# A change to a kernel

A Trainium2 kernel in raw Bass. Each change is traced through the code before it is run; then its result is given, and at the end why.

## The inputs

From the reference program:

~~~python
D_MODEL = 1024
BATCH = 1
SEQ = 512
DEPTH = 2
HEAD_DIM = 64
RET_HEADS = 8
DIL_HEADS = 8
SB_HEADS = D_MODEL // HEAD_DIM
RET_WIDTH = RET_HEADS * HEAD_DIM
DIL_WIDTH = DIL_HEADS * HEAD_DIM
SB_WIDTH = SB_HEADS * HEAD_DIM
HYB_IN = 4 * RET_WIDTH + 3 * DIL_WIDTH
D_FF = 2816
BLOCK = 128
RET_CHUNK = 128
RET_ROPE_THETA = 10000.0
ROPE_THETA = 500000.0
ROPE_DIM = HEAD_DIM // 4
DILATED_PATTERNS = ((128, 1), (512, 4), (2048, 16))
NORM_EPS = 1e-6
GN_EPS = 1e-5
N_EVEN = (DEPTH + 1) // 2
N_ODD = DEPTH // 2
MIX_WIDTH = D_MODEL
POOL_WIDTH = D_MODEL // 2
POOL_WINDOWS = (2, 4, 8, 16)
POOL_GROUPS = len(POOL_WINDOWS)
POOL_GC = POOL_WIDTH // POOL_GROUPS
NSA_HEADS = (MIX_WIDTH - POOL_WIDTH) // HEAD_DIM
KV_GROUPS = 2
HEADS_PER_GROUP = NSA_HEADS // KV_GROUPS
N_BRANCH = 3
CMP_LEN = 32
CMP_STRIDE = 16
SEL_LEN = 64
SEL_TOPN = 16
WINDOW = 512
Q_BLOCK = 128
D_FF_2 = 4 * D_MODEL
ROPE_THETA_2 = 10000.0
EPS = 1e-6
NEG = -1e30
FORCED_SCORE = 1e4
def setup_inputs(seed=0):
    out = dict(first_inputs(seed))
    for name, value in second_inputs(seed + 1).items():
        if name != "x":
            out[name + "_2"] = value
    return out
def setup_inputs(seed=0):
    import zlib
    import numpy as np
    out = dict(_drawn_inputs(seed))
    spreads = {}
    factors = {'ffn1_norm': 3.903,
     'ffn2_norm': 5.185,
     'ret_gn': 6.666,
     'final_norm': 2.67,
     'b_mod_2': 2.736,
     'norm1_2': 6.794,
     'q_norm_2': 8.0,
     'k_norm_2': 8.0}
    for name, (base, spread) in spreads.items():
        noise = np.random.default_rng([zlib.crc32(name.encode()), seed]).standard_normal(out[name].shape)
        drawn = base * np.exp(spread * noise) if base else spread * noise
        out[name] = __import__('jax').numpy.asarray(drawn.astype(out[name].dtype))
    for name, factor in factors.items():
        out[name] = (out[name] * factor).astype(out[name].dtype)
    return out
~~~

## The kernel

This version passes the check below. Parts that the changes do not touch are left out, as marked.

~~~python
from contextlib import ExitStack
import numpy as np
import concourse.bass as bass
from concourse import mybir
P = 128
SEQ = 512
D = 1024
KC = D // P
TB = SEQ // P
HD = 64
DEPTH = 2
D_FF = 2816
D_FF_2 = 4096
RET_W = 512
SLAB = 2048
FF_CHUNKS = D_FF // P
FF2_HALF = D_FF_2 // P // 2
N_CMP, CMP_LEN, CMP_STRIDE = 31, 32, 16
# ... lines 19 to 49 left out
        self.slab = 0
        self.proj = 0
# ... lines 52 to 62 left out
        self.late_split = None
# ... lines 64 to 66 left out
        self.rope = 0
# ... lines 68 to 79 left out
        self.mid = None
        self.soon = None
# ... lines 82 to 95 left out
def hybrid_stack_kernel(nc, A, out, stop=None):
    def slab_cols(w, c0, c1):
        return ("cols", w, c0, c1)
    phases = []
# ... lines 100 to 106 left out
    for l in range(L):
        ffn(3 * l, wslice("ffn1_w_in", l), wslice("ffn1_w_out", l))
        phases.append(("norm", 3 * l + 1, None, None))
        if l % 2 == 0:
# ... lines 111 to 120 left out
            phases.append(("projT", w, [1792], 18, None))
            turn(6, 7, of=of)
            phases.append(("projV", w, [1024, 1280], 0))
            phases.append(("retention", w, [2048, 2304, 2560]))
            phases.append(("group_norm", 0))
# ... lines 126 to 136 stand in the diff
            phases.append(("projT", w, [0, 256, 1024], 8, HD ** -0.5))
            phases.append(("projV", w, [2048, 2304], 0))
            phases.append(("projT", w, [1280], 14, None))
            phases.append(("stick", 0, w, [512, 768, 2560, 2816, 1536, 1792]))
            phases.append(("stick", 1, A["sb_w_out"][0]))
# ... lines 142 to 163 left out
            phases.append(("outp", wslice("w_ff2_2", l), half * FF2_HALF, FF2_HALF // 2, ("mod", l, 5), "act"))
    if stop is not None:
# ... lines 166 to 172 stand in the diff
    with ExitStack() as ctx:
        place = [16512]
# ... lines 175 to 185 left out
        w_hi = sb("w_hi", [P, 2, SLAB], F32R)
        w_lo = sb("w_lo", [P, 2, SLAB], F32R)
        h_at = place[0]
        h_hi = sb("h_hi", [P, KC, SEQ], F32R)
        h_lo_at = place[0]
        h_lo = sb("h_lo", [P, KC, SEQ], F32R)
# ... lines 192 to 197 left out
        nbuf = sb("nbuf", [P, 2, SEQ])
        rstd = sb("rstd", [P, SEQ])
        m_in = sb("m_in", [P, 2, D])
# ... lines 201 to 208 left out
        rcol = sb("rcol", [P, TB])
        r_both = small[:, 32:32 + TB]
        scr = sb("scr", [P, 12, SEQ], F32, at=scr_at)
        p_bufs = sb("p_bufs", [P, 4, SEQ], F32, at=h_at)
        h_lo_f32 = sb("h_lo_f32", [P, 4 * SEQ], F32, at=h_lo_at)
        pT = [sb("pT_even", [P, 13 * P], F32, at=h_lo_at), scr[:, 8:12].rearrange("p a t -> p (a t)")[:, 0:13 * P]]
        hn_s = sb("hn_s", [P, 3, 16])
        hn_r = act[:, 4:6].rearrange("p a t -> p (a t)").rearrange("p (w d) -> p w d", d=HD)
        gn_r = scr[:, 0:2].rearrange("p a t -> p (a t)").rearrange("p (w d) -> p w d", d=HD)
# ... lines 218 to 226 left out
        ps = ctx.enter_context(nc.psum_tensor("ps", [P, 8, SEQ], F32))
# ... lines 228 to 235 left out
        for name in [
            "in_loaded", "first_loaded", "first_hi", "first_lo", "zeroed", "consts_loaded", "bank_done", "bcast_done", "gate_normed", "norm_chain", "x_final", "w_hi_done",
# ... lines 238 to 244 stand in the diff
            "gate_sig", "cm_w", "cm_kp", "cm_h", "cm_act", "cm_o", "cm_k", "kd_copy", "cb_s", "cb_sm",
            "cb_sub", "cb_exp", "cb_t", "cb_pt", "cb_mix", "cb_o", "cb_w", "cb_y", "nh_mm", "nh_t", "nh_v", "oq_hi", "oq_lo", "oq_mm", "oq_x", "mod_silu", "mod_mul", "mod_add", "mod_red",
            "mod_row", "mod_col", "mod_bias", "gmod_one", "gmod_done", "stored", "dve_chain", "act_chain",
# ... lines 248 to 252 left out
        X_PARTS = (0, 2, 5, KC)
        sem_mod_even, sem_mod_odd = sem("mod_loaded_even"), sem("mod_loaded_odd")
        block = ctx.enter_context(nc.Block())
        def load_slab(sp, i, e, fill):
            if not isinstance(i, int) or i >= 2:
                sp.wait_ge(s["w_lo_done"], i - 1)
            for dst, src in fill(raw[:, e % 2]):
                sp.dma_start(dst, src).then_inc(w_loaded[e % 2], 16)
# ... lines 261 to 265 left out
        def split_lo(eng, i, e):
# ... lines 267 to 269 left out
        def part_hi(eng, i, part, parts):
            if part == 0:
                eng.wait_ge(w_loaded[i % 2], i * 16 + (32 - 16 * (i % 2)))
                eng.wait_ge(s["slab_used"], i - 1)
            cols = slice(part * SLAB // parts, (part + 1) * SLAB // parts)
            ins = eng.copy(w_hi[:, i % 2, cols], raw[:, i % 2, cols])
            if part == parts - 1:
                ins.then_inc(s["w_hi_done"], 1)
        def part_lo(eng, i, part, parts):
            if part == 0:
                eng.wait_ge(s["w_hi_done"], i + 1)
            cols = slice(part * SLAB // parts, (part + 1) * SLAB // parts)
            ins = eng.tensor_tensor(w_lo[:, i % 2, cols], raw[:, i % 2, cols], w_hi[:, i % 2, cols].bitcast(F32), ALU.subtract)
            if part == parts - 1:
                ins.then_inc(s["w_lo_done"], 1)
# ... lines 285 to 294 left out
        THREE = ((0, 0), (0, 1), (1, 0))
        def proj_piece_T(pe, e, bank, piece, inc, soon=None):
# ... lines 297 to 377 left out
        def pe_proj(pe, c, n, kind):
# ... lines 379 to 386 left out
            def step(j, e):
# ... lines 388 to 392 left out
                if kind == "G":
                    wbuf, hbuf = (w_hi, w_lo), (h_hi, h_lo)
# ... lines 395 to 398 left out
                    mm.then_inc(s["slab_used"], 1)
# ... lines 400 to 409 left out
                wbuf, hbuf = (w_hi, w_lo), (h_hi, h_lo)
                for t in range(TB):
                    o = ps[:, bank + t // 2, (t % 2) * 256:(t % 2) * 256 + width]
                    for k in range(KC):
                        for m, (a, b) in enumerate(THREE):
                            mm = pe.matmul(o, hbuf[b][:, k, t * P:(t + 1) * P],
                                           wbuf[a][:, (s0 + e) % 2, k * 256:k * 256 + width],
                                           start=(k == 0 and m == 0), stop=(k == KC - 1 and m == 2))
# ... lines 418 to 430 stand in the diff
            c.slab += n
            c.proj += n
        def dense_T(pe, c, n):
            for _ in range(n):
                pe.wait_ge(s["w_lo_done"], c.slab + 1)
                pe.wait_ge(s["evac_act"], c.proj - 1)
                pe.wait_ge(s["evac_dve"], c.proj - 1)
                bank = 4 + 2 * (c.proj % 2)
                wbuf, hbuf = (w_hi, w_lo), (h_hi, h_lo)
                for piece in range(2):
                    for k in range(KC):
                        at = k * 256 + piece * P
                        for m, (a, b) in enumerate(THREE):
                            mm = pe.matmul(ps[:, bank + piece], wbuf[a][:, c.slab % 2, at:at + P], hbuf[b][:, k],
                                           start=(k == 0 and m == 0), stop=(k == KC - 1 and m == 2))
                            if piece == 1 and k == KC - 1 and m == 2:
                                mm.then_inc(s["slab_used"], 1)
# ... lines 448 to 450 left out
        def pe_next_half(pe, c):
            wbuf, hbuf = (w_hi, w_lo), (h_hi, h_lo)
# ... lines 453 to 482 left out
        def advance(fill, n):
            for _ in range(n):
                next(fill, None)
        def pe_out_half(pe, c, banks=(2, 3)):
            nb = len(banks)
            wbuf, hbuf = (w_hi, w_lo), (h_hi, h_lo)
            for d in range(KC):
                if d % 4 == 0:
                    pe.wait_ge(s["w_lo_done"], c.slab + 1)
# ... lines 492 to 495 left out
                for k in range(4):
                    at = k * SEQ + (d % 4) * P
                    for m, (a, b) in enumerate(THREE):
                        mm = pe.matmul(ps[:, banks[d % nb]], wbuf[a][:, c.slab % 2, at:at + P], hbuf[b][:, 4 + k],
                                       start=(k == 0 and m == 0), stop=(k == 3 and m == 2))
                        if k == 3 and m == 2:
                            mm.then_inc(s["slab_used" if d % 4 == 3 else "oq_mm"], 1)
# ... lines 503 to 508 stand in the diff
            return lo + (12 * d + 11) // per
        def pe_outp(pe, c, n, after="act"):
            s0, r0 = c.slab, c.outp
            wbuf, abuf = (w_hi, w_lo), (a_hi, a_lo)
# ... lines 513 to 519 left out
            def begin(j):
                pe.wait_ge(s["w_lo_done"], j + (s0 + 1))
# ... lines 522 to 570 left out
        def beside_proj(eng, c, n, last, step_work, split, a_split=None):
# ... lines 572 to 591 left out
        def a_split_hi(eng, c, j, e, ahead=0):
# ... lines 593 to 598 left out
        def a_split_lo(eng, c, j, e, ahead=0):
# ... lines 600 to 630 left out
        def pe_rope(pe, c, xs, rot):
            for i, (x, o) in enumerate(xs):
                n = c.rope + i
                if n >= 2:
                    pe.wait_ge(s["rope_sin"], n - 1)
                pe.matmul(o, C(rot), x, start=True, stop=True).then_inc(s["rope_rot"], 1)
            c.rope += len(xs)
        def dve_rope(eng, c, xs, cos, sin, tmp):
            for i, (x, o) in enumerate(xs):
                n, width = c.rope + i, x.shape[-1]
                deep = tmp.shape[1] == 4
                xc, xs_ = tmp[:, n % 2 if deep else 0, 0:width], tmp[:, 2 + n % 2 if deep else 1, 0:width]
                if n and not deep:
                    eng.wait_ge(s["rope_done"], n)
                eng.tensor_tensor(xc, x, C(cos, 0, width), ALU.mult).then_inc(s["rope_cos"], 1)
                eng.wait_ge(s["rope_rot"], n + 1)
                eng.tensor_tensor(xs_, o, C(sin, 0, width), ALU.mult).then_inc(s["rope_sin"], 1)
                eng.wait_ge(s["rope_cos"], n + 1)
                eng.wait_ge(s["rope_sin"], n + 1)
                eng.tensor_tensor(x, xc, xs_, ALU.add).then_inc(s["rope_done"], 1)
            c.rope += len(xs)
        def hn_width(x):
            return [(b, min(P, x.shape[-1] - b * P)) for b in range((x.shape[-1] + P - 1) // P)]
        def pe_hn_sum(pe, c, sqs, col):
            c.hnsq += len(sqs)
            pe.wait_ge(s["hn_sq"], c.hnsq)
            for j, x in enumerate(sqs):
                for b, m in hn_width(x):
                    at = col + 8 * j + 2 * b
                    mm = pe.matmul(ps[0:m, 3, at:at + 2], x[:, b * P:b * P + m], C("head_cols"), start=True, stop=True)
            mm.then_inc(s["hn_sum"], 1)
# ... lines 662 to 665 left out
        def dve_hn_factor(eng, c, m, w, col, upto=None, eps=EPS):
# ... lines 667 to 678 left out
        def pe_hn_bcast(pe, c, x, o, r, j):
            for b, m in hn_width(x):
                at = 8 * j + 2 * b
                mm = pe.transpose(o[:, b * P:b * P + m], r[0:m, at:at + 2].rearrange("p h d -> p (h d)"),
                                  C("ident")[0:m, 0:m])
            mm.then_inc(s["hn_bcast"], 1)
        def dve_hn_scale(eng, c, x, o, gain):
            c.hn += 1
            eng.wait_ge(s["hn_bcast"], c.hn)
            eng.scalar_tensor_tensor(x, x, gain, o, ALU.mult, ALU.mult).then_inc(s["hn_done"], 1)
        def qk_rows(h):
            return slice((h % 2) * HD, (h % 2) * HD + HD)
        def att_unit(spec, i):
# ... lines 692 to 698 stand in the diff
            return small[:, 8 + 8 * (ag % 2):16 + 8 * (ag % 2)]
        p_rec = small[:, 24:32].rearrange("p (i o) -> p i o", o=2)
        def rec_wide(c):
            return scr[:, 2 * (1 - c.outp % 2)].rearrange("p (i o d) -> p i o d", o=2, d=HD)
        def o_bank(ag):
# ... lines 704 to 710 stand in the diff
            for i in range(-1, n + 1):
                if i + 1 < n:
                    hp, br, I = att_unit(spec, i + 1)
                    a = c.att + i + 1
                    pe.wait_ge(s["att_max"], 2 * a)
                    for o in range(2):
                        h = 2 * hp + o
                        pe.matmul(ps[:, o, 0:(I + 1) * P], spec["q"](h)[:, I * P:(I + 1) * P],
                                  spec["k"](br, h)[:, 0:(I + 1) * P], start=True, stop=True).then_inc(s["att_s"], 1)
                if i >= 1 and i % 4 == 0:
# ... lines 721 to 723 left out
                    for I in range(TB):
                        mm = pe.transpose(ps[:, r_bank(ag), I * P:(I + 1) * P],
                                          rec_wide(c)[:, I].rearrange("p o d -> p (o d)"), C("ident"))
# ... lines 727 to 734 stand in the diff
                    hp, br, I = att_unit(spec, i - 1)
                    a, ag = c.att + i - 1, c.attg + (i - 1) // 4
                    pe.wait_ge(s["att_pt"], 2 * (a + 1))
                    if I == 3:
# ... lines 739 to 745 stand in the diff
                    I = att_unit(spec, i)[2]
                    a = c.att + i
                    pe.wait_ge(s["att_exp"], 2 * (a + 1))
                    for o in range(2):
                        for b in range(I + 1):
# ... lines 751 to 756 left out
        def act_attention(eng, c, spec, hook):
# ... lines 758 to 761 left out
            for i in range(-1, n + 1):
                if i + 1 < n:
                    I = att_unit(spec, i + 1)[2]
# ... lines 765 to 767 left out
                    for o in range(2):
                        eng.wait_ge(s["att_max"], 2 * a + o + 1)
                        p = p_buf(a, o, (I + 1) * P)
                        eng.activation(p, p, ACT.Exp, bias=p_top(a)[:, o:o + 1], scale=-1.0,
                                       accum_out=p_den(ag)[:, 2 * I + o:2 * I + o + 1]).then_inc(s["att_exp"], 1)
                if 0 <= i < n:
                    I = att_unit(spec, i)[2]
                    a = c.att + i
                    eng.wait_ge(s["att_o"], a)
# ... lines 777 to 783 stand in the diff
                if i >= 0 and i % 4 == 3:
                    ag = c.attg + i // 4
                    eng.wait_ge(s["att_r"], ag + 1)
                    eng.copy(nbuf[:, ag % 2], ps[:, r_bank(ag)]).then_inc(s["att_rc"], 1)
# ... lines 788 to 797 left out
        def dve_attention(eng, c, spec, hook, gain):
            n = 4 * len(spec["pairs"])
            n_mm = c.oq // 4 * 3
            for i in range(n + 2):
                hook(i)
                if i < n:
                    I = att_unit(spec, i)[2]
                    W = (I + 1) * P
# ... lines 806 to 860 left out
        def link(eng, ins, also=None):
# ... lines 862 to 868 left out
        def _(sp):
            c = Cursor()
            def rows(w):
                return w.rearrange("(k p) n -> p k n", p=P)
# ... lines 873 to 896 left out
            for pi, ph in enumerate(phases):
                if ph[0] == "proj":
                    kind, w, off = ph[2][0]
                    def fill(dst, j):
                        d3 = dst.rearrange("p (k n) -> p k n", n=256)
# ... lines 902 to 907 left out
                elif ph[0] == "outp":
                    w, c0, n = ph[1:4]
                    def fill(dst, j):
# ... lines 911 to 915 left out
                elif ph[0] in ("projT", "projV", "retention") or ph[:2] == ("stick", 0):
                    for col in ph[3] if ph[0] == "stick" else ph[2]:
                        def fill(dst, j):
                            d3 = dst.rearrange("p (k n) -> p k n", n=256)
                            return [(d3[:, a * 4:a * 4 + 4, :], rows(ph[2] if ph[0] == "stick" else ph[1])[:, a * 4:a * 4 + 4, col:col + 256])
# ... lines 921 to 931 stand in the diff
                    for col in (0, SEQ):
                        def fill(dst, j):
                            d3 = dst.rearrange("p (k n) -> p k n", n=SEQ)
                            return [(d3[:, a * 2:a * 2 + 2, :], rows(w_out)[:, a * 2:a * 2 + 2, col:col + SEQ])
                                    for a in range(2)]
                        load(1, fill)
                elif ph[0] == "projG":
                    def fill(dst, j):
                        d3 = dst.rearrange("p (k n) -> p k n", n=256)
# ... lines 941 to 943 left out
                elif ph[0] == "rope" and not decays_asked:
                    decays_asked = True
                    sp.wait_ge(s["x_ready"], KC * sum(q[0] == "outp" for q in phases[:pi]))
                    sp.dma_start(scr[:, 0:8], A["decays"].rearrange("h p t -> p h t")).then_inc(s["dec_loaded"], 16)
# ... lines 948 to 966 left out
        dil_spec = {
            "pairs": [(hp, 0) for hp in range(4)], "y": 16, "mask": "mask_dil", "gate": None, "fill": (8, 12), "parts": 2,
            "q": lambda h: act[qk_rows(h), DIL_AT[h // 2]],
            "k": lambda br, h: act[qk_rows(h), DIL_AT[4 + h // 2]],
            "v": lambda br, h, b: ret_v[:, b, h * HD:(h + 1) * HD],
        }
# ... lines 973 to 985 left out
        def slab_rope(c, j):
            bank = 4 + 2 * ((c.proj - 1) % 2)
            return [(act[:, 8 + j + 4 * a], ps[:, bank + a]) for a in range(2)]
# ... lines 989 to 993 left out
        rope_tmp = scr[:, 8:12]
# ... lines 995 to 1030 left out
        def evac_projection(ph, i, bank, mine):
            src = ps[:, bank + mine]
            if ph[0] == "retention":
                return act[:, 8 + i + 4 * mine], src
            if ph[0] == "projT":
                return act[:, ph[3] + 2 * i + mine], src
            src = src.rearrange("p (a n) -> p a n", a=2)
            two = slice(2 * mine, 2 * mine + 2)
            if ph[2][0] == 1536:
                return nsa_v[:, two], src
            v = ret_v if ph[2][0] in (1024, 3072, 3328) else head_v
            i += ph[3]
            return v[:, two, 256 * i:256 * i + 256], src
        STEPS = ("rope", "group_norm", "turn", "nsa_pre", "nsa")
        def beside_projection(eng, c, ph, last, split, mine, name, next_ph=None, only=None):
            for i in range(len(ph[2])) if only is None else [only]:
                eng.wait_ge(s["slab_used"], c.slab + 1)
                bank = 4 + 2 * (c.proj % 2)
                if split is None:
                    pass
                elif mine == 0 or i < len(ph[2]) - 1 or next_ph not in STEPS:
                    split(eng, c.slab + 2, c.slab)
                else:
                    c.late_split = lambda n=c.slab: split(eng, n + 2, n)
                if ph[0] == "projG":
                    if mine == 0:
                        eng.copy(gates_T, ps[0:24, bank]).then_inc(s[name], 1)
                    else:
                        eng.wait_ge(s[name], c.proj)
                        eng.sem_inc(s[name], 1)
                elif not c.deferred:
                    dst, src = evac_projection(ph, i, bank, mine)
                    (eng.copy if mine == 0 else eng.tensor_copy)(dst, src).then_inc(s[name], 1)
                elif ph[0] in ("projT", "retention") and mine == 1:
                    eng.wait_ge(s["rstd_done"], c.norm)
                    for piece in range(2):
                        dst, src = evac_projection(ph, i, bank, piece)
                        scale = ph[4] if ph[0] == "projT" and ph[4] is not None and i < 2 else 1.0
                        ins = eng.scalar_tensor_tensor(dst, src, scale, rstd[:, :], ALU.mult, ALU.mult)
                    ins.then_inc(s[name], 1)
                elif ph[0] == "projV" and mine == 0:
                    eng.wait_ge(s["rstd_done"], c.norm)
                    for b in range(TB):
                        dst, src = evac_projection(ph, i, bank, b // 2)
                        ins = eng.mul(dst[:, b % 2], src[:, b % 2], rcol[:, b:b + 1])
                    ins.then_inc(s[name], 1)
                else:
                    if c.proj:
                        eng.wait_ge(s[name], c.proj)
                    eng.sem_inc(s[name], 1)
                c.slab += 1
                c.proj += 1
# ... lines 1083 to 1086 left out
        def _(pe):
# ... lines 1088 to 1092 left out
            for ph in phases:
# ... lines 1094 to 1126 left out
                elif ph[0] == "rope":
                    pe.wait_ge(s["evac_dve"], c.proj - 1)
                    pe_rope(pe, c, rope_xs(c, ph[1]), ph[2])
                elif ph[0] == "turn":
                    def mid(xs=last_turn(c), n=c.proj):
                        pe.wait_ge(s["evac_dve"], n)
                        pe_rope(pe, c, xs, "rot_dil")
                    c.mid = mid
                elif ph[0] == "retention":
                    projected = c.proj
                    pe.wait_ge(s["rope_done"], c.rope)
                    fill = dense_T(pe, c, len(ph[2]))
                    for i in range(17):
                        if i < 16:
                            pair, J = i // 4, i % 4
                            for o in range(2):
                                if i:
                                    pe.wait_ge(s["ret_p"], 2 * i - 1 + o)
# ... lines 1145 to 1156 stand in the diff
                                pe.wait_ge(s["evac_act"], projected)
                                pe.wait_ge(s["evac_dve"], projected)
                            if J == 0 and pair >= 2:
                                pe.wait_ge(s["ret_copy"], pair - 1)
                            for o in range(2):
                                h = 2 * pair + o
                                pe.wait_ge(s["ret_p"], 2 * i - 1 + o)
                                pe.matmul(ps[qk_rows(o), pair % 2, J * P:], ret_v[:, J, h * HD:(h + 1) * HD],
                                          scr[:, 8 + 2 * ((i - 1) % 2) + o, 0:SEQ - J * P], start=(J == 0), stop=(J == 3)
                                          ).then_inc(s["ret_o"], 1)
                elif ph[0] == "group_norm":
                    step = ph[1]
                    if step == 0:
# ... lines 1170 to 1194 stand in the diff
                    q_at, k_at, v_of, _ = sb_homes(half)
                    if half == 0:
                        pe.wait_ge(s["evac_act"], c.proj - 2)
                        pe.wait_ge(s["evac_dve"], c.proj - 2)
# ... lines 1199 to 1219 left out
                    def sb_a(v):
                        u = u0 + v
                        J = sb_unit(v)[1]
# ... lines 1223 to 1274 left out
                elif ph[0] == "nsa":
# ... lines 1276 to 1294 left out
                    for g in range(2):
                        pe.wait_ge(s["cb_pt"], 2 * l + g + 1)
                        for j in range(2):
                            pe.matmul(ps[:, 4 + 2 * g + j], v_cmp[:, g, j * P:(j + 1) * P], scr[:, 4 + g],
                                      start=True, stop=True).then_inc(s["cb_mix"], 1)
# ... lines 1300 to 1306 stand in the diff
                        pe.matmul(ps[:, 2 + g % 2], pool_w[:, g], act[:, 8 + g], start=True, stop=True
                                  ).then_inc(s["pl_mm"], 1)
                    pe_attention(pe, c, nsa_spec, pool)
                elif ph[0] == "nsa_pre":
                    l, step = ph[1:]
                    h0, d0 = 2 + 4 * l, 4 + 7 * l
                    def k_turn():
                        pe.wait_ge(s["hn_done"], d0 + 7)
                        pe_rope(pe, c, [(k_compressed, ps[:, 2, 0:N_CMP])], "rot")
                    def q_late():
                        pe.wait_ge(s["hn_chain"], h0 + 3)
# ... lines 1318 to 1321 left out
                    if step == 1:
# ... lines 1323 to 1327 left out
                        fill = dense_T(pe, c, 1)
# ... lines 1329 to 1377 left out
        def _(eng):
# ... lines 1379 to 1385 left out
            for pi, ph in enumerate(phases):
# ... lines 1387 to 1468 left out
                elif ph[0] == "group_norm":
                    step = ph[1]
                    if step == 2:
                        eng.activation(act[:, 16:20], act[:, 16:20], ACT.Silu).then_inc(s["ret_gate"], 1)
                    if step in (1, 2):
                        act_hn_root(eng, c, P, 16)
                    if step in (0, 1):
                        if step == 1:
                            eng.wait_ge(s["hn_sum"], 1)
                        for i in range(2):
                            g = 2 * step + i
                            eng.wait_ge(s["ret_cen"], g + 1)
# ... lines 1481 to 1491 stand in the diff
                    act_attention(eng, c, dil_spec, hook)
                elif ph[0] == "stick":
# ... lines 1494 to 1499 left out
                    def sb_logs(v):
                        u = u0 + v
                        J = sb_unit(v)[1]
                        W = SEQ - J * P
                        if J == 3 and u >= 8:
                            eng.wait_ge(s["sb_a"], 8 * (u // 4 - 1))
                        if half and J == 3 and v == 4:
                            eng.wait_ge(s["slab_used"], s0)
                        for o in range(2):
                            eng.wait_ge(s["sb_z"], 2 * u + o + 1)
                            eng.activation(sb_sp(u, o), sb_bank(u, o)[:, 0:W], ACT.Abs).then_inc(s["sb_abs"], 1)
# ... lines 1511 to 1516 left out
                    def sb_weights(v):
                        u = u0 + v
                        W = SEQ - sb_unit(v)[1] * P
# ... lines 1520 to 1632 left out
        def _(eng):
# ... lines 1634 to 1636 left out
            for g in range(DEPTH * 6):
# ... lines 1638 to 1665 left out
                if part == 5:
# ... lines 1667 to 1671 left out
                    for half in range(2):
                        scale = mods[:, l * 48 + (3 * half + 1) * KC:l * 48 + (3 * half + 2) * KC]
                        eng.tensor_scalar(gmod[:, l, half], scale, 1.0, None, ALU.add).then_inc(s["gmod_one"], 1)
                        eng.wait_ge(s["gmod_one"], 2 * l + half + 1)
                        ins = eng.tensor_tensor(gmod[:, l, half], gmod[:, l, half],
                                                PR("norms", (7 + 2 * l + half) * KC, KC), ALU.mult)
                    ins.then_inc(s["gmod_done"], 1)
            eng.wait_ge(s["consts_loaded"], 16)
            sums = [m_in[:, 0, 0:SEQ], m_in[:, 1, 0:SEQ]]
            n_sum = n_tail = 0
            for pi, ph in enumerate(phases):
# ... lines 1683 to 1689 stand in the diff
                        eng.wait_ge(s["evac_dve"], n_proj - 1 + g // 2)
                    u = act[:, 8 + g]
# ... lines 1692 to 1706 left out
                    eng.tensor_tensor(u, mean, u, ALU.subtract).then_inc(s["pl_x"], 1)
                    eng.wait_ge(s["pl_x"], 4 * l + g + 1)
        @block.vector
        def _(eng):
# ... lines 1711 to 1722 left out
            def scale(g, bank):
                dve_hn_scale(eng, c, act[:, g], ps[:, bank], PR("ret_gn", g))
                eng.wait_ge(s["hn_done"], c.hn)
                eng.wait_ge(s["ret_gate"], 1)
                eng.tensor_tensor(act[:, g], act[:, g], act[:, 16 + g], ALU.mult).then_inc(s["ret_y"], 1)
            for pi, ph in enumerate(phases):
# ... lines 1729 to 1832 left out
                            eng.tensor_tensor(dst, st[:, 0:SEQ], st[:, SEQ:], ALU.mult).then_inc(s["evac_dve"], 1)
# ... lines 1834 to 1839 left out
                            eng.tensor_tensor(dst, st, st, ALU.mult).then_inc(s["evac_dve"], 1)
# ... lines 1841 to 1878 left out
                elif ph[0] == "rope":
                    eng.wait_ge(s["evac_dve"], c.proj)
                    dve_rope(eng, c, rope_xs(c, ph[1]), ph[3], ph[4], rope_tmp)
                elif ph[0] == "retention":
                    eng.wait_ge(s["dec_loaded"], 16)
                    def gn_copy(g):
                        eng.wait_ge(s["ret_o"], 8 * (g + 1))
                        eng.tensor_copy(act[:, g], ps[:, g % 2]).then_inc(s["ret_copy"], 1)
                    for i in range(16):
                        pair, J = i // 4, i % 4
                        W = SEQ - J * P
                        for o in range(2):
                            eng.wait_ge(s["ret_s"], 2 * i + 1 + o)
                            if i >= 2:
# ... lines 1893 to 1906 stand in the diff
                    def center(g):
                        eng.wait_ge(s["ret_mean"], g + 1)
                        eng.tensor_tensor(act[:, g], act[:, g], ps[:, g % 2], ALU.subtract).then_inc(s["ret_cen"], 1)
# ... lines 1910 to 1915 stand in the diff
                        center(3)
                        eng.wait_ge(s["ret_cen"], 4)
                    elif step == 2:
                        scale(0, 0)
                        scale(1, 1)
                        dve_hn_factor(eng, c, P, 16, 0, eps=GN_EPS)
                elif ph[0] == "turn":
                    eng.wait_ge(s["evac_dve"], c.proj)
                    dve_rope(eng, c, last_turn(c), "cos_dil", "sin_dil", rope_tmp)
# ... lines 1925 to 1940 stand in the diff
                    dve_attention(eng, c, dil_spec, hook, lambda d: 1.0)
                elif ph[0] == "stick":
# ... lines 1943 to 2095 left out
                elif ph[0] == "nsa_pre":
# ... lines 2097 to 2108 left out
                    elif step == 1:
# ... lines 2110 to 2119 left out
                        eng.wait_ge(s["hn_done"], c.hn)
# ... lines 2121 to 2132 left out
                    elif step == 4:
                        eng.wait_ge(s["hn_done"], c.hn)
                        dve_rope(eng, c, [(act[:, 14 + i], ps[:, i]) for i in range(2)], "cos", "sin", tmp)
                        dve_hn_scale(eng, c, k_compressed, ps[:, 2, 192:192 + N_CMP], PR("k_norm", 3 * l))
                        late()
                        eng.wait_ge(s["hn_done"], c.hn)
# ... lines 2139 to 2146 stand in the diff
    def put(name, value):
        at, width = CONST_COLS[name]
        t[:, at:at + width] = value
# ... lines 2150 to 2237 left out
    A = {n: nc.dram_tensor(f"in_{n}", a.shape, mybir.dt.from_np(a.dtype), kind="ExternalInput").ap()
         for n, a in arrays.items()}
# ... lines 2240 to 2243 left out
~~~

## The check

Each version is built for the chip and then run in the instruction-level simulator with its race detector on. The run must end, and the outputs must be finite and agree with the reference within bounds. A version can fail by a data race, a semaphore race, a deadlock, NaN or inf, wrong values, a read of memory that it has not written, or a refusal by the build. The simulator fills memory that was never written with NaN and refuses most reads of bytes that still belong to an earlier tile.

## Change 1, to the kernel above

~~~diff
--- before.py
+++ after.py
@@ -126,11 +126,9 @@
             phases.append(("projT", w, [2816], 20, None))
             phases.append(("group_norm", 1))
             phases.append(("turn",))
+            phases.append(("group_norm", 2))
             phases.append(("projV", w, [3072], 0))
-            phases.append(("group_norm", 2))
-            phases.append(("projV", w, [3328], 1))
-            phases.append(("group_norm", 3))
-            phases.append(("dilated", A["hyb_w_out"][0], ("one",)))
+            phases.append(("dilated", A["hyb_w_out"][0], ("projV", w, [3328], 1)))
             phases.append(("outp", A["hyb_w_out"][0], 4, 2, ("one",), "att"))
         else:
             w = A["sb_w_in"][0]
@@ -166,7 +164,7 @@
         phases = phases[:stop]
     def slabs_of(ph):
         return {"proj": lambda: len(ph[2]), "outp": lambda: ph[3], "projT": lambda: len(ph[2]),
-                "projV": lambda: len(ph[2]), "projG": lambda: 1, "nsa": lambda: 3, "dilated": lambda: 2, "stick": lambda: 6 if ph[1] == 0 else 2,
+                "projV": lambda: len(ph[2]), "projG": lambda: 1, "nsa": lambda: 3, "dilated": lambda: 3, "stick": lambda: 6 if ph[1] == 0 else 2,
                 "retention": lambda: len(ph[2])}.get(ph[0], lambda: 0)()
     N_SLABS = sum(slabs_of(ph) for ph in phases)
     last_slabs = max(i for i, ph in enumerate(phases) if slabs_of(ph))
@@ -238,7 +236,7 @@
             "w_lo_done", "slab_used", "evac_act", "evac_dve", "a_hi_done", "a_lo_done", "up_normed", "x_ready",
             "sq_done", "sums_done", "sums_copied", "ssq_done", "rms_done", "rstd_done", "h_full", "h_hi_done", "h_lo_done", "rope_cos",
             "rope_rot", "rope_sin", "rope_done", "hn_sq", "hn_sum", "hn_ms", "hn_rms", "hn_chain", "hn_bcast",
-            "hn_done", "dec_loaded", "ret_s", "ret_p", "ret_o", "ret_copy", "ret_mean", "ret_cen", "ret_gate",
+            "hn_done", "dv_half", "dec_loaded", "ret_s", "ret_p", "ret_o", "ret_copy", "ret_mean", "ret_cen", "ret_gate",
             "ret_y", "att_s", "att_max", "att_exp", "att_t", "att_pt", "att_o", "att_rec", "att_r", "att_rc", "att_w",
             "att_y", "sb_z", "sb_abs", "sb_e", "sb_ln", "sb_sp", "sb_msk", "sb_sum",
             "sb_cut", "sb_a", "sb_exp", "sb_o", "sb_y", "pl_sum", "pl_tail", "pl_x", "pl_mm", "gate_t",
@@ -418,13 +416,16 @@
                     if t == 0 and c.mid:
                         c.mid()
                         c.mid = None
+                    elif t == 1 and c.soon:
+                        c.soon()
+                        c.soon = None
                 mm.then_inc(s["slab_used"], 1)
             lo = 0
             if q0 < 2:
                 for j in range(2 - q0):
                     step(j, j)
                 lo = 2 - q0
-            elif c.soon:
+            elif c.soon and n > 1:
                 step(0, 0)
                 lo = 1
             first_then_pairs(pe, lo, n, step)
@@ -503,6 +504,25 @@
                             c.slab += d % 4 == 3
                             c.oq += 1
                         yield
+        def pe_dil_values(pe, c):
+            pe.wait_ge(s["w_lo_done"], c.slab + 1)
+            wbuf, hbuf = (w_hi, w_lo), (h_hi, h_lo)
+            for n, (ks, pair) in enumerate(((range(4, KC), 0), (range(4, KC), 1), (range(4), 0), (range(4), 1))):
+                for k in ks:
+                    for t in (2 * pair, 2 * pair + 1):
+                        for m, (a, b) in enumerate(THREE):
+                            mm = pe.matmul(ps[:, 2 + pair, (t % 2) * 256:(t % 2) * 256 + 256],
+                                           hbuf[b][:, k, t * P:(t + 1) * P],
+                                           wbuf[a][:, c.slab % 2, k * 256:k * 256 + 256],
+                                           start=(k == 4 and t % 2 == 0 and m == 0), stop=(k == 3 and m == 2),
+                                           skip_group_check=True)
+                            if k == ks[-1] and t % 2 == 1 and m == 2 and n == 1:
+                                mm.then_inc(s["dv_half"], 1)
+                            elif k == ks[-1] and t % 2 == 1 and m == 2 and n == 3:
+                                mm.then_inc(s["slab_used"], 1)
+                                c.slab += 1
+                                c.proj += 1
+                            yield
         POOL_UNITS = (0, 1, 3, 4)
         def half_unit(spec, d):
             lo, per = spec["fill"]
@@ -692,7 +712,11 @@
             hp, br = spec["pairs"][i // 4]
             return hp, br, 3 - i % 4
         def p_buf(a, o, W):
-            return p_bufs[:, 2 * (a % 2) + o, 0:W]
+            return (scr[:, 4:8] if a < 8 else p_bufs)[:, 2 * (a % 2) + o, 0:W]
+        def p_T(a, o):
+            if o == 0 and a < 8:
+                return m_in[:, :, :].rearrange("p a t -> p (a t)")[:, 0:13 * P]
+            return pT[o]
         def p_top(a):
             return small[:, 2 * (a % 4):2 * (a % 4) + 2]
         def p_den(ag):
@@ -704,7 +728,7 @@
             return 4 + ag % 2
         def r_bank(ag):
             return 5 - ag % 2
-        def pe_attention(pe, c, spec, pool=None):
+        def pe_attention(pe, c, spec, beside=None):
             n = 4 * len(spec["pairs"])
             lo, per = spec["fill"]
             fill = pe_out_half(pe, c)
@@ -727,8 +751,8 @@
                     mm.then_inc(s["att_r"], 1)
                 if i == 0:
                     wait_projections(pe, c)
-                if pool and i in POOL_UNITS:
-                    pool(POOL_UNITS.index(i))
+                if beside:
+                    beside(i)
                 if lo <= i < n:
                     advance(fill, per)
                 if i >= 1:
@@ -739,7 +763,7 @@
                         pe.wait_ge(s["att_rc"], ag)
                     for o in range(2):
                         mm = pe.matmul(ps[qk_rows(o), o_bank(ag), I * P:], spec["v"](br, 2 * hp + o, I),
-                                       pT[o][:, 4 * I * P:(3 * I + 4) * P], start=(I == 3), stop=(I == 0),
+                                       p_T(a, o)[:, 4 * I * P:(3 * I + 4) * P], start=(I == 3), stop=(I == 0),
                                        skip_group_check=True)
                     mm.then_inc(s["att_o"], 1)
                 if 0 <= i < n:
@@ -777,7 +801,7 @@
                     back = 2 if I == 3 else 0
                     for o in range(2):
                         eng.wait_ge(s["att_t"], 2 * a + o + 1)
-                        to = pT[o][:, (I - back) * P:(4 * I + 3 - back) * P].rearrange("p (b n) -> p b n", n=3 * P)
+                        to = p_T(a, o)[:, (I - back) * P:(4 * I + 3 - back) * P].rearrange("p (b n) -> p b n", n=3 * P)
                         eng.copy(to[:, :, back * P:(back + 1) * P],
                                  ps[:, 6 + o, 0:(I + 1) * P].rearrange("p (b n) -> p b n", n=P)
                                  ).then_inc(s["att_pt"], 1)
@@ -921,11 +945,11 @@
                                     for a in range(2)]
                         load(1, fill)
                 elif ph[0] in ("nsa", "dilated") or ph[:2] == ("stick", 1):
-                    if ph[0] == "nsa":
-                        col = ph[2][0]
+                    if ph[0] in ("nsa", "dilated"):
+                        w_v, col = (ph[3] if ph[0] == "nsa" else ph[2])[1], (ph[3] if ph[0] == "nsa" else ph[2])[2][0]
                         def fill(dst, j):
                             d3 = dst.rearrange("p (k n) -> p k n", n=256)
-                            return [(d3[:, a * 4:a * 4 + 4, :], rows(ph[3][1])[:, a * 4:a * 4 + 4, col:col + 256])
+                            return [(d3[:, a * 4:a * 4 + 4, :], rows(w_v)[:, a * 4:a * 4 + 4, col:col + 256])
                                     for a in range(2)]
                         load(1, fill)
                     w_out = {"nsa": lambda: ph[4], "dilated": lambda: ph[1], "stick": lambda: ph[2]}[ph[0]]()
@@ -1145,12 +1169,12 @@
                                 rows = qk_rows(o)
                                 pe.matmul(ps[:, 2 + o, 0:SEQ - J * P], act[rows, K0 + pair, J * P:(J + 1) * P],
                                           act[rows, Q0 + pair, J * P:], start=True, stop=True).then_inc(s["ret_s"], 1)
-                            if J == 3 and pair:
+                            if i in (10, 15):
                                 pe.wait_ge(s["rope_sin"], c.rope)
-                            advance(fill, 12)
-                            if J == 2 and pair:
+                            advance(fill, 9)
+                            if i in (8, 13):
                                 pe.wait_ge(s["evac_dve"], c.proj)
-                                pe_rope(pe, c, slab_rope(c, pair - 1), "rot_dil")
+                                pe_rope(pe, c, slab_rope(c, 0 if i == 8 else 1), "rot_dil")
                         if i:
                             pair, J = (i - 1) // 4, (i - 1) % 4
                             if i == 1:
@@ -1170,25 +1194,39 @@
                         pe.wait_ge(s["ret_copy"], 4)
                         for g in (0, 1):
                             pe.matmul(ps[:, g], C("bones"), act[:, g], start=True, stop=True).then_inc(s["ret_mean"], 1)
+                        def mid(xs=slab_rope(c, 2), n=c.proj):
+                            pe.wait_ge(s["evac_dve"], n)
+                            pe_rope(pe, c, xs, "rot_dil")
+                        c.mid = mid
                     elif step == 1:
+                        pe.wait_ge(s["rope_sin"], c.rope)
                         pe_hn_sum(pe, c, [nbuf[:, 0], nbuf[:, 1]], 0)
                         pe.wait_ge(s["ret_cen"], 2)
                         for g in (2, 3):
                             pe.matmul(ps[:, g - 2], C("bones"), act[:, g], start=True, stop=True).then_inc(s["ret_mean"], 1)
                     elif step == 2:
-                        pe.wait_ge(s["ret_cen"], 4)
-                        pe.wait_ge(s["hn_chain"], 1)
-                        for g in (0, 1):
-                            pe_hn_bcast(pe, c, act[:, g], ps[:, g], gn_r, g)
-                        pe_hn_sum(pe, c, [nbuf[:, 0], nbuf[:, 1]], 0)
-                    elif step == 3:
-                        pe.wait_ge(s["hn_chain"], 2)
-                        pe.wait_ge(s["hn_done"], 2)
-                        for g in (0, 1):
-                            pe_hn_bcast(pe, c, act[:, 2 + g], ps[:, 2 + g], gn_r, g)
+                        def soon():
+                            pe.wait_ge(s["ret_cen"], 4)
+                            pe.wait_ge(s["hn_chain"], 1)
+                            for g in (0, 1):
+                                pe_hn_bcast(pe, c, act[:, g], ps[:, g], gn_r, g)
+                            pe_hn_sum(pe, c, [nbuf[:, 0], nbuf[:, 1]], 0)
+                        c.soon = soon
                 elif ph[0] == "dilated":
                     pe.wait_ge(s["rope_done"], c.rope)
-                    pe_attention(pe, c, dil_spec)
+                    pe.wait_ge(s["hn_done"], 2)
+                    values, projected = pe_dil_values(pe, c), c.proj + 1
+                    def beside(i):
+                        if i in (0, 2):
+                            g = i // 2
+                            pe.wait_ge(s["hn_chain"], 2)
+                            pe.wait_ge(s["hn_done"], 2 + g)
+                            pe_hn_bcast(pe, c, act[:, 2 + g], ps[:, 5], gn_r, g)
+                        if 0 <= i < 6:
+                            advance(values, 16)
+                        elif i == 8:
+                            pe.wait_ge(s["evac_act"], projected)
+                    pe_attention(pe, c, dil_spec, beside)
                 elif ph[0] == "stick":
                     half = ph[1]
                     u0 = 16 * half
@@ -1300,7 +1338,10 @@
                     keep_warm(pe, 2, 5)
                     pe.wait_ge(s["cb_o"], 2 * (l + 1))
                     pe.wait_ge(s["cb_y"], 2 * (l + 1))
-                    def pool(g):
+                    def pool(i):
+                        if i not in POOL_UNITS:
+                            return
+                        g = POOL_UNITS.index(i)
                         pe.wait_ge(s["pl_x"], 4 * l + g + 1)
                         if g >= 2:
                             pe.wait_ge(s["oq_lo"], 8 + 4 * l + g - 1)
@@ -1481,11 +1522,24 @@
                             eng.activation(nbuf[:, i], act[:, g], ACT.Square).then_inc(s["hn_sq"], 1)
                 elif ph[0] == "dilated":
                     wait_projections(eng, c)
+                    eng.wait_ge(s["mod_row"], 16 * 5)
                     c.base = 16
+                    c.slab += 1
+                    c.proj += 1
                     def hook(i):
-                        if 2 <= i < 6:
-                            eng.wait_ge(s["ret_y"], i - 1)
-                            eng.copy(h_hi[:, 2 + i], act[:, i - 2]).then_inc(s["oq_hi"], 1)
+                        if 3 <= i < 7:
+                            if i == 3:
+                                eng.wait_ge(s["dv_half"], 1)
+                            eng.wait_ge(s["ret_y"], i - 2)
+                            eng.copy(h_hi[:, 1 + i], act[:, i - 3]).then_inc(s["oq_hi"], 1)
+                            if i == 6:
+                                eng.wait_ge(s["slab_used"], c.slab)
+                                for b in range(TB):
+                                    dst, src = evac_projection(ph[2], 0, 2, b // 2)
+                                    ins = eng.mul(dst[:, b % 2], src[:, b % 2], rcol[:, b:b + 1])
+                                ins.then_inc(s["evac_act"], 1)
+                        elif 7 <= i < 11:
+                            part_hi(eng, c.slab + 1, i - 7, 4)
                         elif i == 13:
                             eng.wait_ge(s["att_y"], c.yt + 2)
                             a_split_hi(eng, c, 0, 0)
@@ -1683,7 +1737,7 @@
                 if ph[0] != "nsa":
                     continue
                 l = ph[1]
-                n_proj = sum(1 if q[0] == "nsa" else slabs_of(q) for q in phases[:pi] if q[0] in ("proj", "projT", "projV", "projG", "nsa", "retention"))
+                n_proj = sum(1 if q[0] in ("nsa", "dilated") else slabs_of(q) for q in phases[:pi] if q[0] in ("proj", "projT", "projV", "projG", "nsa", "retention", "dilated"))
                 for g, win in enumerate(POOL_WINDOWS):
                     if g % 2 == 0:
                         eng.wait_ge(s["evac_act"], n_proj - 1 + g // 2)
@@ -1893,14 +1947,15 @@
                                 eng.wait_ge(s["ret_o"], 2 * (i - 2) + 1 + o)
                             eng.tensor_tensor(scr[:, 8 + 2 * (i % 2) + o, 0:W], ps[:, 2 + o, 0:W],
                                               scr[:, 2 * pair + o, 0:W], ALU.mult).then_inc(s["ret_p"], 1)
-                        if J == 0 and pair:
-                            beside_projection(eng, c, ph, last, split_lo, 1, "evac_dve", None, pair - 1)
+                        if i in (6, 11):
+                            beside_projection(eng, c, ph, last, split_lo, 1, "evac_dve", None, 0 if i == 6 else 1)
                         if J == 1 and pair:
                             gn_copy(pair - 1)
-                        if J == 2 and pair:
+                        if i in (8, 13):
                             eng.wait_ge(s["evac_dve"], c.proj)
-                            dve_rope(eng, c, slab_rope(c, pair - 1), "cos_dil", "sin_dil", nbuf)
+                            dve_rope(eng, c, slab_rope(c, 0 if i == 8 else 1), "cos_dil", "sin_dil", nbuf)
                     gn_copy(3)
+                    beside_projection(eng, c, ph, last, split_lo, 1, "evac_dve", None, 2)
                     eng.wait_ge(s["ret_copy"], 4)
                 elif ph[0] == "group_norm":
                     step = ph[1]
@@ -1910,6 +1965,9 @@
                     if step == 0:
                         center(0)
                         center(1)
+                        eng.wait_ge(s["evac_dve"], c.proj)
+                        dve_rope(eng, c, slab_rope(c, 2), "cos_dil", "sin_dil", rope_tmp)
+                        eng.wait_ge(s["rope_done"], c.rope)
                     elif step == 1:
                         dve_hn_factor(eng, c, P, 16, 0, eps=GN_EPS)
                         center(2)
@@ -1925,16 +1983,22 @@
                 elif ph[0] == "dilated":
                     wait_projections(eng, c)
                     c.base = 16
+                    c.slab += 1
+                    c.proj += 1
                     def hook(i):
-                        if 3 <= i < 7:
-                            part_lo(eng, c.slab + 1, i - 3, 4)
-                        if i in (1, 2):
-                            scale(1 + i, 1 + i)
-                        elif 4 <= i < 8:
-                            eng.wait_ge(s["oq_hi"], i - 3)
-                            eng.wait_ge(s["ret_y"], i - 3)
-                            eng.tensor_tensor(h_lo[:, i], act[:, i - 4], h_hi[:, i].bitcast(F32), ALU.subtract
+                        if i in (1, 3):
+                            scale(2 + i // 2, 5)
+                        elif 5 <= i < 9:
+                            eng.wait_ge(s["oq_hi"], i - 4)
+                            eng.wait_ge(s["ret_y"], i - 4)
+                            eng.tensor_tensor(h_lo[:, i - 1], act[:, i - 5], h_hi[:, i - 1].bitcast(F32), ALU.subtract
                                               ).then_inc(s["oq_lo"], 1)
+                            if i == 8:
+                                eng.wait_ge(s["slab_used"], c.slab)
+                                eng.wait_ge(s["evac_dve"], c.proj - 1)
+                                eng.sem_inc(s["evac_dve"], 1)
+                        elif 9 <= i < 13:
+                            part_lo(eng, c.slab + 1, i - 9, 4)
                         elif i == 15:
                             eng.wait_ge(s["att_y"], c.yt + 2)
                             a_split_lo(eng, c, 0, 0)
@@ -2139,8 +2203,7 @@
                         dve_rope(eng, c, [(k_compressed, ps[:, 2, 0:N_CMP])], "cos_cmp", "sin_cmp", tmp)
                         link(eng, eng.memset(p_cmp[:, :, :, N_CMP:], 0.0))
                 if c.late_split and ph[0] in STEPS and phases[pi + 1][0] not in STEPS:
-                    if phases[pi + 1][0] != "dilated":
-                        c.late_split()
+                    c.late_split()
                     c.late_split = None
 def constants():
     t = np.zeros((P, N_CONST), np.float32)
~~~

### Trace

1. The hunks in order, without judgement.
- Phases: `group_norm 2` moves before `projV [3072]`. `group_norm 3` and `projV [3328]` go, and `dilated` carries the 3328 projection.
- `slabs_of`: dilated goes from 2 to 3. New semaphore `dv_half`.
- V step: `c.soon` runs at t == 1, and the early step needs `n > 1`.
- `pe_dil_values`: banks 2 and 3, `h_hi`/`h_lo`, one weight slab.
- `p_buf` uses `scr[:, 4:8]` and `p_T` uses `m_in` for a < 8. `pool` becomes `beside(i)`.
- sp `fill` for dilated: one 256-column slab first.
- Retention: `advance(fill, 9)`, with the ropes moved to i = 8, 13 and to `group_norm 0`.
- `group_norm` on PE: `mid` and `soon` closures. Dilated PE: bank 5 for the `gn_r` broadcasts.
- `pool(i)` filters its own index.
- Dilated ACT hook: `h_hi` copies at 3..6, V evacuation at 6, `part_hi` at 7..10.
- gpsimd `n_proj` counts dilated.
- DVE: retention positions 6, 11 and end; the third rope; dilated hook with `scale` at 1 and 3, `h_lo` at 5..8, `part_lo` at 9..12.
- `late_split` loses its exception for dilated.

2. Slab count. Formerly V3072, V3328 and two output slabs made 4; now it is 1 + 3 = 4. Call V3072 slab n, V3328 n+1, and the outputs n+2 and n+3. sp loads the 256-column slab first, then columns 0 and 512. Closed by `"dilated": lambda: 3`.

3. Does retention finish its three slabs at 9 per trip? One slab is 2·8·3 = 48 products, three are 144, and 16·9 = 144. Slab 0 ends in trip 5 (54), slab 1 in trip 10 (99), slab 2 in trip 15. DVE evacuates at 6, 11 and the end. Slab 2 reuses slab 0's bank from product 97, inside trip 10, and `if i in (10, 15): pe.wait_ge(s["rope_sin"], c.rope)` precedes that advance. The lines after the last product in `dense_T` are left out, so the cursor update there is not visible.

4. The third rope. DVE in `group_norm 0` waits on `rope_rot`, which `mid` supplies during `projT [2816]`. The place where a T step calls `c.mid` is left out, so it is not judged. The temporaries `scr[:, 8:12]` were read by the `ret_o` products, and `gn_copy(3)` waits `ret_o` 32 beforehand. That buffer closes.

5. `projV [3072]` on PE: t == 0 runs the turn, t == 1 runs `soon`. DVE does `group_norm 1`, `turn`, `group_norm 2`, in the order in which PE supplies `rope_rot` and then `hn_bcast`. Banks 0 and 1 hold the means of groups 2 and 3 until `ret_cen` 4, which `soon` waits for. Closed.

6. `pe_dil_values`: each of the four groups is 4·2·3 = 24 products, 96 in all, against 6 trips of 16. The 48th, in trip 2, raises `dv_half`; the 96th, in trip 5, raises `slab_used`. Only k == 4 with even t has `start`. The odd half of the bank then finds its bits clear and overwrites, which the Trainium skill's PSUM page gives as the idiom for disjoint columns in one bank. Bank 3 last held the norm sums, and `pe.wait_ge(s["hn_chain"], 2)` at i = 0 precedes the first product. Arithmetic closes.

7. Are `h_hi` and `h_lo` overwritten too soon? Chunks 4..7 are replaced after `dv_half`, by which time their products are done. Chunks 0..3 become `p_bufs` and `pT_even` at a = 8. DVE's hook(8) and ACT's hook(6) both wait `slab_used`. Bank 2/3 values go to `ret_v` columns 256:512, and PE waits `evac_act` at i = 8, before unit 8 is used at i = 9. Closed.

8. `m_in` as `p_T`: 13·128 = 1664 floats fit in 2048. ACT waits `mod_row` 80 first. How many modulation loads remain after that is in left-out lines, so this stays open and is not a finding.

9. Weight splitting in dilated. ACT in `projV [3072]` splits the high part of n+2, and DVE the low part. After `c.slab += 1` both cursors stand at n+2, so `part_hi(eng, c.slab + 1, i - 7, 4)` and `part_lo(eng, c.slab + 1, i - 9, 4)` concern slab n+3. Formerly the projection of 3328 on ACT had already split that slab's high part. Now ACT's hook is the only printed writer of it.
- `part_hi` raises `w_hi_done` only `if part == parts - 1`, part 3, hook(10) on ACT.
- `part_lo` at part 0 executes `eng.wait_ge(s["w_hi_done"], i + 1)`, that is n+4, in DVE's hook(9).
- Before hook(10) the count is n+3.

10. Question: can ACT reach hook(10) while DVE stands in hook(9)? DVE's loop reads `hook(i)` and then `if i < n: I = att_unit(spec, i)[2]`, so unit 9's maximum comes after hook(9). ACT's loop at trip i first takes unit i+1 and executes `eng.wait_ge(s["att_max"], 2 * a + o + 1)` before its `Exp`. At ACT trip 8 that unit is 9, so `att_max` 19 is needed. DVE has completed units 0..8, hence 18.
- ACT stops in trip 8, having issued at most hook(7) and hook(8), parts 0 and 1.
- DVE stops in hook(9), waiting for part 3.
Each waits for the other.

11. Could another reading save it? The line that calls ACT's hook is left out. With `hook(i)` anywhere in a trip, or even one trip early, hook(10) still lies after the trip-8 wait. The other pairing supports the plain reading: ACT copies `h_hi` in hook(3) and DVE waits for it in hook(5), two trips later, which this pipeline allows (ACT trip 3 needs unit 4, done by DVE trip 4). By the same distance, DVE could wait for hook(10) no earlier than trip 12; it waits at 9. The unit numbering is confirmed on PE: `pe.wait_ge(s["att_max"], 2 * a)` with a = c.att + i + 1 needs units 0..i before scores i+1, so maxima are made one unit per DVE trip, not ahead.

12. Does an earlier stop come first? ACT hook(3) needs `dv_half` from PE trip 2 and `ret_y` 1; both are available. DVE hook(3) needs the second broadcast, issued by PE at i = 2 after `hn_done` 3 from DVE hook(1). ACT hook(6) needs PE trip 5. DVE hook(8) needs `slab_used` and its own evacuation count. All are reachable, so the machine gets to DVE trip 9.

13. Weighing. The `mod_row` count and the call of `mid` in a T step are open on unseen lines. The cycle of steps 9 and 10 needs no particular timing: DVE waits for `w_hi_done` n+4 before unit 9's maximum, and ACT needs that maximum before it can raise the count. Forecast: the kernel stops in the dilated attention with ACT and DVE waiting on each other.

Verdict before the run: it deadlocks (chance of passing: 4 in 100).

### Result

The version deadlocked.

~~~text
DeadlockException: Deadlock detected!
simulate(): machine quiescent with 42 timeline(s) still parked — deadlock:
  core 0 I-11078: parked on SemWait { wait: SyncWait { sync_type: semaphore, id: 151, ant_name: Some("att_max"), wait_mode: sem_ge_imm, wait_value: Some(19), wait_reg: None }, receive_overhead_ns: 8 }
  core 0 I-14070: parked on SemWait { wait: SyncWait { sync_type: semaphore, id: 119, ant_name: Some("x_ready"), wait_mode: sem_ge_imm, wait_value: Some(16), wait_reg: None }, receive_overhead_ns: 8 }
  core 0 I-15185: parked on SemWait { wait: SyncWait { sync_type: semaphore, id: 111, ant_name: Some("w_hi_done"), wait_mode: sem_ge_imm, wait_value: Some(49), wait_reg: None }, receive_overhead_ns: 7 }
  core 0 I-234: parked on SemWait { wait: SyncWait { sync_type: semaphore, id: 112, ant_name: Some("w_lo_done"), wait_mode: sem_ge_imm, wait_value: Some(49), wait_reg: None }, receive_overhead_ns: 0 }
  core 0 I-2845: parked on SemWait { wait: SyncWait { sync_type: semaphore, id: 151, ant_name: Some("att_max"), wait_mode: sem_ge_imm, wait_value: Some(20), wait_reg: None }, receive_overhead_ns: 29 }
[cut]
~~~

## Trying a fix

Steps 9 and 10 found it: `w_hi_done` 49 is DVE's hook(9), n+4 with n = 45; `att_max` 19 is ACT's trip 8, and 20 PE's trip 9. The message is cut. The high part must be complete by ACT's hook(7); delaying `part_lo` would press PE's trip 12.

~~~diff
--- before.py
+++ after.py
@@ -1539,6 +1539,6 @@
                                     ins = eng.mul(dst[:, b % 2], src[:, b % 2], rcol[:, b:b + 1])
                                 ins.then_inc(s["evac_act"], 1)
-                        elif 7 <= i < 11:
-                            part_hi(eng, c.slab + 1, i - 7, 4)
+                        elif i == 7:
+                            part_hi(eng, c.slab + 1, 0, 1)
                         elif i == 13:
                             eng.wait_ge(s["att_y"], c.yt + 2)
~~~

One whole-slab copy in hook(7) raises `w_hi_done` to n+4. ACT's trip 7 needs no maximum after unit 8's, which DVE makes before hook(9). The copy's own waits end with the values of PE trip 5 and the slab's load. DVE still ends `part_lo` in hook(12), while PE's second output slab is due in trip 12. The open risks are `m_in` behind `mod_row` 80 and left-out waits; a second fault there could now show. Chance of passing: 66 in 100.

The patched version passed the check.

The run confirms the cure: the high copy now stands in ACT's hook(7), whose trip needs no maximum that DVE makes after its wait in hook(9), though the patched version was not run on a chip. No wait is added; the copy's spread over four trips is given up. "must be complete by ACT's hook(7)" holds only while `part_lo` stays at hook(9) and, for hook(8), rests on the left-out place of ACT's hook call. The check reports no other fault.

## Why change 1 failed

The deciding rule comes from the code: each engine's program meets its waits in order, so an engine cannot wait for a count whose raiser first needs something that the waiter makes later. Before the change, ACT split that slab's high part during the projection of 3328, ahead of the attention loop, so DVE's `part_lo` depended on no attention trip. A chip would hang too; the Trainium skill's page on hangs lists unsatisfiable semaphore waits as a cause.

The trace in hindsight. Steps 9 and 10 decided it, and they hold. Step 11's two-trip distance is what the repair uses, from hook(7) to hook(9).

Steps 3, 4, 8 and 11 touched left-out lines: the end of `dense_T`, the call of `c.mid` in a T step, the later modulation loads and the place of ACT's hook call. The failing run reached DVE's hook(9), so retention, the third rope and the dilated values do not stop it earlier. The patched version keeps those lines and passes, which settles the `m_in` doubt for the simulator.

To carry over. When work is spread over per-trip hooks of two engines, find the trip that raises the count waited for and the trip that waits for it, then check that the waiter has already supplied everything that the raiser needs from it, directly or through another engine, to get there.
